# A change to a kernel

A Trainium2 kernel in raw Bass. Each change is traced through the code before it is run; then its result is given, and at the end why.

## The inputs

From the reference program:

~~~python
D_MODEL = 1024
BATCH = 1
SEQ = 512
DEPTH = 2
N_MEM = 256
EPS = 1e-6
SC_WIDTH = D_MODEL // 2
SC_GROUPS = 8
CONV_K = 3
POOL_WIDTH = D_MODEL // 2
POOL_WINDOWS = (2, 4, 8, 16)
POOL_GROUP = POOL_WIDTH // len(POOL_WINDOWS)
EVEN_IN = 3 * SC_WIDTH + POOL_WIDTH
EVEN_MIX = SC_WIDTH + POOL_WIDTH
ML_HEADS = 4
ML_HEAD_DIM = 128
ML_WIDTH = ML_HEADS * ML_HEAD_DIM
ML_CHUNK = 64
MLA_HEADS = 8
QK_NOPE = 64
QK_ROPE = 32
V_DIM = 64
Q_LORA = 384
KV_LORA = 256
MLA_WIDTH = MLA_HEADS * V_DIM
Q_BLOCK = 128
ROPE_THETA = 10000.0
ODD_SIZES = (ML_WIDTH, ML_WIDTH, ML_WIDTH, ML_WIDTH, 2 * ML_HEADS, Q_LORA, KV_LORA, QK_ROPE)
ODD_SPLIT = tuple(int(v) for v in np.cumsum(ODD_SIZES)[:-1])
ODD_IN = sum(ODD_SIZES)
ODD_MIX = ML_WIDTH + MLA_WIDTH
XA_HEADS = 4
XA_HEAD_DIM = 128
XA_WIDTH = XA_HEADS * XA_HEAD_DIM
FFN_HIDDEN = ((8 * D_MODEL + 3 * 256 - 1) // (3 * 256)) * 256
N_EVEN = (DEPTH + 1) // 2
N_ODD = DEPTH // 2
D_MIX = D_MODEL
N_DIRS = 2
DN_HEADS = 4
DN_DK = 128
def setup_inputs(seed=0):
    out = dict(first_inputs(seed))
    for name, value in second_inputs(seed + 1).items():
        if name != "x":
            out[name + "_2"] = value
    return out
def setup_inputs(seed=0):
    import zlib
    import numpy as np
    out = dict(_drawn_inputs(seed))
    spreads = {}
    factors = {'norm_xattn_g': 4.639,
     'mem_norm_g': 3.179,
     'od_q_norm_g': 8.0,
     'od_kv_norm_g': 6.548,
     'ffn1_norm_2': 3.444,
     'dn_norm_2': 19.439,
     'hy_f_freq_2': 8.0,
     'hy_norm_2': 13.217,
     'ffn2_norm_2': 5.882,
     'final_norm_2': 8.42}
    for name, (base, spread) in spreads.items():
        noise = np.random.default_rng([zlib.crc32(name.encode()), seed]).standard_normal(out[name].shape)
        drawn = base * np.exp(spread * noise) if base else spread * noise
        out[name] = __import__('jax').numpy.asarray(drawn.astype(out[name].dtype))
    for name, factor in factors.items():
        out[name] = (out[name] * factor).astype(out[name].dtype)
    return out
~~~

## The kernel

This version passes the check below. Parts that the changes do not touch are left out, as marked.

~~~python
from contextlib import ExitStack
import numpy as np
import concourse.bass as bass
from concourse import mybir
ALU = mybir.AluOpType
ACT = mybir.ActivationFunctionType
AX = mybir.AxisListType
F32 = mybir.dt.float32
F32R = mybir.dt.float32r
P = 128
S = 512
TC = S // P
D = 1024
KD = D // P
M_MEM = 256
# ... lines 16 to 18 left out
TILES = 16
EVEN_ORDER = [3, 2, 1, 0]
# ... lines 21 to 29 left out
    def __init__(self, kind, name="", gain="", src="", dest="", out="", chunks=0, n=0, c0=0, d0=0, k0=0,
                 nb=0, kc=0, upb=1, bpu=1, scale=1.0, layer=0, step=0, half=False, whole=False, first=0, hold=False):
        self.kind, self.name = kind, name
        self.gain = gain
        self.src, self.c0 = src, c0
        self.dest, self.d0 = dest, d0
# ... lines 36 to 39 left out
        self.nb, self.kc, self.upb, self.bpu = nb, kc, upb, bpu
        self.layer, self.step = layer, step
# ... lines 42 to 49 left out
def linear(name, nblocks, kc, upb=1, bpu=1, out="fm", **kw):
# ... lines 51 to 63 left out
def schedule():
    stages = []
# ... lines 66 to 100 left out
    for st in stages:
        st.reader = reader
        if st.kind == "norm" and st.src == "X":
            reader = st
        st.plain = plain
        st.late = st.kind == "norm" and st.src == "X"
        st.fused = st.gain == "ffn1n0"
        st.own, st.early, st.turned = st.n, 0, 0
        plain += st.kind == "latent"
        if st.kind in ("norm", "rms"):
# ... lines 111 to 117 left out
        st.opens = st.kind == "linear" and prev is not None and prev.late
# ... lines 119 to 122 left out
        elif st.kind not in ("silu_qk", "rope", "net", "prep"):
# ... lines 124 to 126 left out
        st.next_unit = u
        st.u0, st.b0, st.h0, st.nrm, st.ffn = u, b, h, norms, ffns
        st.sq0, st.su0, st.sa0 = squared, summed, added
        st.paired = st.kind in ("norm", "rms") and st.src in ("X", "HY")
        st.alone = st.late and st.own == st.n
        st.nth = seen.get(st.kind, 0)
# ... lines 133 to 156 left out
    for n, st in enumerate(hyenas):
        st.nrm_hy = n
        joined = stages[stages.index(st) + 1]
        joined.joins = st
        st.joined_by = joined
    for st in stages:
        st.n_blocks = b
        st.last = st.kind == "linear" and st.u0 + st.nu == u
# ... lines 165 to 169 left out
def units_plain(w, kc=None):
    kc = w.shape[0] // P
# ... lines 172 to 182 left out
def pack_weights(t, stages):
    even = [c * P for c in EVEN_ORDER]
    units = []
    for st in stages:
# ... lines 187 to 314 left out
def hyena_constants():
# ... lines 316 to 320 left out
    feats = np.concatenate([t, np.cos(ang), -np.sin(ang)], 1).astype(f32)
# ... lines 322 to 337 left out
def const_columns():
# ... lines 339 to 345 left out
    rot = np.zeros((P, P), np.float32)
# ... lines 347 to 359 left out
def build(nc, wall, xT, memT, params, consts, pos, poolw, params2, consts2, feats, decays, mats, filters, out):
    stages, n_units = schedule()
# ... lines 362 to 366 left out
    with ctx:
# ... lines 368 to 384 left out
        def sem(name):
            return ctx.enter_context(nc.semaphore(name))
# ... lines 387 to 392 left out
        RAW = [place(f"RAW{i}", [P, TILES * P]) for i in range(2)]
        WH = [place(f"WH{i}", [P, TILES * P], F32R) for i in range(2)]
        WL = [place(f"WL{i}", [P, TILES * P], F32R) for i in range(2)]
        mem_at = top[0]
        MEM = place("MEM", [P, KD, M_MEM])
        PAR = place("PAR", [P, n_par])
        CON = place("CON", [P, n_const])
        ONES = place("ONES", [P, P])
        EPSC = place("EPSC", [P, 1])
        T = place("T", [P, 2, S])
        SQ = place("SQ", [P, 2, S])
# ... lines 404 to 423 left out
        EV_S = put("EV_S", [P, 2, S])
        EV_PD = put("EV_PD", [P, 4, S])
        POOLW = put("POOLW", [P, 4, P])
        MSQ = put("MSQ", [P, KD, M_MEM])
        put = arena(low)
        XQ = put("XQ", [P, XH, S])
# ... lines 430 to 435 left out
        OZ = put("OZ", [P, 18, S])
        MV = put("MV", [P, TC, S])
        QM = put("QM", [96, 8, S])
        KM = put("KM", [96, 8, S])
        VM = put("VM", [P, TC, S])
        LSQ = place("LSQ", [P, 2, S], at=low + 4 * S * (18 + 4 + 8))
        MPT = OZ[:, 0:5, :].rearrange("p a b -> p (a b)")
        QR = put("QR", [P, 2, S])
        MP = place("MP", [P, TC, S], at=put.at[0] - 4 * 2 * S)
        MS = place("MS", [P, 3, TC], at=put.at[0] + 4 * 2 * S)
        COS = place("COS", [P, S], at=put.at[0])
        SIN = place("SIN", [P, S], at=put.at[0] + 4 * S)
# ... lines 448 to 459 left out
        POSI = place("POSI", [P, S], mybir.dt.int32, at=low)
        ANG = place("ANG", [P, 4, S], at=low + 4 * S)
        DEST = {"XQ": XQ, "OZ": OZ, "MV": MV, "QM": QM, "KM": KM, "VM": VM, "QR": QR}
# ... lines 463 to 465 left out
        rot = CON[:, ccol["rot"][0]:ccol["rot"][0] + P]
# ... lines 467 to 475 left out
        ACC = ctx.enter_context(nc.psum_tensor("ACC", [P, 4, S], F32))
        MIX = ctx.enter_context(nc.psum_tensor("MIX", [P, 4, S], F32))
# ... lines 478 to 483 left out
        fin_var = sem("fin_var")
# ... lines 485 to 491 stand in the diff
        unit_done = sem("unit_done")
        block_done = sem("block_done")
# ... lines 494 to 521 left out
        mem_dve = sem("mem_dve")
# ... lines 523 to 533 stand in the diff
        ma_exp = sem("ma_exp")
# ... lines 535 to 548 left out
        ml_ssq = sem("ml_ssq")
# ... lines 550 to 556 stand in the diff
        dn_sq = sem("dn_sq")
# ... lines 558 to 593 left out
        dn_upd = sem("dn_upd")
# ... lines 595 to 601 stand in the diff
        hy_arg = sem("hy_arg")
        hy_sin = sem("hy_sin")
# ... lines 604 to 611 stand in the diff
        kf_fd = sem("kf_fd")
# ... lines 613 to 627 left out
        def periods(eng, st, body):
            n = -(-st.nb // (2 * st.bpu))
            lo = 1 if st.opens else 0
# ... lines 631 to 637 stand in the diff
                for i in range(lo, hi):
                    body(i)
            for i in range(max(hi, lo), n):
# ... lines 641 to 648 left out
        def in_period(st, i):
            per = 2 * st.bpu
            return range(min(per, st.nb - i * per) if isinstance(i, int) else per)
        hyena_out = [st for st in stages if st.joins]
        latent = [st for st in stages if st.kind == "latent"][0]
        def unit_of(st, i, j):
# ... lines 655 to 660 stand in the diff
            return MIX[:, 2, :] if h < 3 else ACC[:, 3 if after_cells % 2 == 0 else 0, :]
        def bank_order(st, n):
            turned = n % 2 and hyena_out[st.layer].b0 % 2
            return (2, 3, 0, 1) if turned else (0, 1, 2, 3)
        def causal_scores(h):
            one, two = 2 * (h % 2), 2 * (h % 2) + 1
# ... lines 667 to 669 left out
        def done_after(st, i, j):
            n, add = unit_of(st, i, (j // st.bpu + 1) * st.upb)
            return n + add
        pcol2, n_par2 = param2_columns()
        ccol2, cvals2 = const2_columns()
        PAR2 = place("PAR2", [P, n_par2], at=mem_at)
        CON2 = place("CON2", [P, cvals2.shape[1]], at=mem_at + (4 * n_par2 + 31) // 32 * 32)
# ... lines 677 to 694 left out
        WMLP = put("WMLP", [64, 192])
# ... lines 696 to 726 left out
        WF = place("WF", [P, 2, 2, S], at=x_at)
        DEC = place("DEC", [P, 4, S], at=x_at + 4 * 4 * S)
# ... lines 729 to 738 left out
        FEAT = place("FEAT", [33, S], at=(nc.sbuf_usable_end - 4 * S) // 32 * 32)
# ... lines 740 to 745 left out
        def _(sp):
            sp.dma_start(PAR[:], params).then_inc(par_landed, 16)
            sp.dma_start(RAW[0][:, 0:8 * P], wall[0:1, :, 0:8 * P]).then_inc(half_landed, 16)
            sp.dma_start(X[:, 0:2, :], xT[:, 0:2, :]).then_inc(x_landed[0], 16)
            sp.dma_start(RAW[0][:, 8 * P:], wall[0:1, :, 8 * P:]).then_inc(w_landed[0], 16)
            sp.dma_start(X[:, 2:4, :], xT[:, 2:4, :]).then_inc(x_landed[1], 16)
            sp.dma_start(X[:, 4:8, :], xT[:, 4:8, :]).then_inc(x_landed[2], 16)
            def load(st, i, j):
                n, add = unit_of(st, i, j)
                if isinstance(i, int) and n + add == 0:
                    return
# ... lines 757 to 768 stand in the diff
                    L = st.layer
                    for h in range(4):
                        sp.wait_ge(dn_at, 4 * L + h + 1)
# ... lines 772 to 776 left out
                    sp.wait_ge(blocks_sent, 512 * (L + 1))
                    sp.dma_start(BG[0:64], blocks_in[0:64]).then_inc(blocks_landed, 16)
                    sp.dma_start(BA[64:128], blocks_in[64:128]).then_inc(blocks_landed, 16)
                    sp.wait_ge(blocks_solved, L + 1)
                    sp.dma_start(blocks_out, BX[:]).then_inc(solved_sent, 16)
                    sp.wait_ge(solved_sent, 16 * (L + 1))
                    sp.wait_ge(dn_zero, 3 * L + 3)
                    for p in range(2):
                        for b in range(4):
                            rows = slice(32 * b, 32 * b + 32)
                            for d, dst in ((0, XI), (1, XIT)):
                                src = blocks_out.rearrange("(d b p m) r x -> d b p r m x", d=2, b=4, p=2)[d, b, p]
                                sp.dma_start(dst[rows, d, 8 * p:8 * p + 8, rows], src).then_inc(solved_landed[p], 16)
                if st.kind == "hyena":
                    sp.wait_ge(kf_k, 2 * st.layer + 2)
                if st.kind == "linear":
                    periods(sp, st, lambda i: [load(st, i, j) for j in range(len(in_period(st, i)) * st.upb // st.bpu)])
            for k in range(KD // 2):
                sp.wait_ge(out_ready, k + 1)
                sp.dma_start(out[:, 2 * k:2 * k + 2, :], X[:, 2 * k:2 * k + 2, :]).then_inc(out_done, 16)
            sp.wait_ge(out_done, 16 * KD // 2)
        @block.gpsimd
        def _(pool):
# ... lines 800 to 815 stand in the diff
                    pool.dma_start(FWK[:].rearrange("p a b c d -> p (a b c d)"), mats[:, 0:2048]).then_inc(kf_fwd, 16)
# ... lines 817 to 845 left out
# ... lines 846 to 863 stand in the diff
                    pool.tensor_scalar(WF[64:P, :, 1, :], WF[64:P, :, 0, :], -1.0, None, ALU.mult).then_inc(kf_grown, 1)
        @block.tensor
        def _(pe):
# ... lines 867 to 870 left out
            def keep_clock(bank, n):
                for _ in range(n):
                    pe.matmul(bank[:, 0:P], ONES[:], ONES[:], start=True, stop=True)
            def pe_linear(st):
# ... lines 875 to 877 left out
                def period(i):
# ... lines 879 to 886 left out
                    for j in in_period(st, i):
                        b = i * bpp + (st.b0 + j)
                        pair = (st.b0 + j) % 2
                        first_block = st.opens and isinstance(i, int) and i == j == 0
# ... lines 891 to 896 stand in the diff
                            slot = n % 2
                            first_unit = isinstance(i, int) and n + add == 0
                            if first_unit:
                                pe.wait_ge(half_lo, 1)
                            else:
                                pe.wait_ge(w_lo, n + add + 1)
# ... lines 903 to 947 left out
                            if j % st.bpu == st.bpu - 1:
                                last.then_inc(unit_done, 1)
                        if st.name == "od_rest" and (i, j) == (1, 0):
# ... lines 951 to 956 stand in the diff
# ... lines 957 to 1039 left out
            def pe_norm(st):
# ... lines 1041 to 1047 stand in the diff
                    sum_paired(st)
# ... lines 1049 to 1073 left out
            def memory_scale():
# ... lines 1075 to 1081 stand in the diff
                        pooled_group(at, g)
            def pooled_group(at, g):
                pe.wait_ge(pooled, at + 1)
                pe.matmul(MIX[:, g, :], POOLW[:, g, :], EV_PD[:, at, :], start=True, stop=True).then_inc(pool_ready, 1)
            def pe_xattn(st):
                o = st.nth * XH
                def scores(h):
                    if h < 2:
                        pe.wait_ge(block_done, st.b0 - 1 + h)
                    if h >= 2:
                        pe.wait_ge(xs_exp, o + h - 1)
                    for tc in range(TC):
                        dst = ACC[:, 2 * (h % 2):2 * (h % 2) + 2, :].rearrange("p a (b n) -> p (a b) n", b=2)[:, tc]
# ... lines 1095 to 1428 left out
                signal_spectrum(1, 0, (0, 1)).then_inc(hy_sp, 1)
# ... lines 1430 to 1436 stand in the diff
                    rhs, rows = T[0:64, 1, :], 64
                pe.matmul(MIX[0:64, 1, :], WMLP[0:rows, 64 * st.step:64 * st.step + 64], rhs, start=True, stop=True)\
                    .then_inc(hy_lin, 1)
            def pe_hyena(st):
# ... lines 1441 to 1471 left out
                inverse(2 * L)
# ... lines 1473 to 1489 stand in the diff
                        n = P * (tc + 1)
# ... lines 1491 to 1601 left out
            for st in stages:
                {"linear": pe_linear, "norm": pe_norm, "rms": pe_norm, "mem": lambda st: None, "latent": lambda st: None,
                 "even": pe_even, "xattn": pe_xattn, "rope": lambda st: None, "mla": pe_mla, "mlstm": pe_mlstm,
                 "net": pe_net, "prep": pe_prep, "silu_qk": lambda st: None, "delta": pe_delta, "hyena": pe_hyena}[st.kind](st)
# ... lines 1606 to 1618 stand in the diff
                        b = i * (2 * st.bpu) + (st.b0 + j)
                        pair = (st.b0 + j) % 2
                        for q in range(st.upb):
# ... lines 1622 to 1641 stand in the diff
                                act.wait_ge(unit_done, st.u0)
                                late_hi(st.feeds, c, c + 2)
                            act.wait_ge(block_done, b + 1)
                            square_pair(st.feeds, c // 2)
                        if st.name == "od_rest" and (i, j) == (0, 0):
# ... lines 1647 to 1652 stand in the diff
                        if st.out in ("conv5", "conv3"):
                            act.wait_ge(block_done, b + 1)
                            for m in range(2):
                                ch = i * 4 + (2 * (st.first + j) + m)
                                dst = DEST[st.dest][:, bass.ds(ch, 1), :].rearrange("p a n -> p (a n)")
# ... lines 1658 to 1665 left out
                        if st.out == "even" and j == 0:
                            act.wait_ge(unit_done, done_after(st, i, j))
# ... lines 1668 to 1777 left out
            def copy_turned(st, h):
# ... lines 1779 to 1782 left out
                act.activation(XPT[:, h % 2, :, :], MIX[:, 0:2, :], ACT.Copy).then_inc(xs_copied, 1)
            def act_mem(st):
                hi_chunks(st.h0, range(KD), M_MEM)
            def latent_squares():
                act.wait_ge(block_done, [st.b0 for st in stages if st.name == "od_rest"][0])
# ... lines 1788 to 1790 left out
                act.activation(T[:, 1, :], OZ[:, 2, :], ACT.Square).then_inc(sq_ready, 1)
# ... lines 1792 to 1795 left out
            def act_latent(st):
                act.wait_ge(unit_done, st.next_unit)
                act.wait_ge(norm_done, st.plain + 1)
# ... lines 1799 to 1805 stand in the diff
            def memory_root():
# ... lines 1807 to 1813 left out
            def act_prep(st):
                L = st.layer
                if st.step == 1:
                    act.wait_ge(silu_done, 2 * L + 1)
                    for m in range(4):
                        dst = SQ[:] if m == 0 else SQ6[:, 2 * m - 2:2 * m, :]
                        act.activation(dst, DQ[:, 2 * m:2 * m + 2, :], ACT.Square).then_inc(dn_sq, 1)
# ... lines 1821 to 1843 left out
            def act_delta(st):
# ... lines 1845 to 1847 left out
                def decays(h):
# ... lines 1849 to 1960 left out
            def act_hyena(st):
                L = st.layer
                for o in range(2):
                    n = 2 * L + o
                    if o:
                        for half in (1, 0):
                            act.wait_ge(hy_zt, 4 * L + 4 - half)
                            act.activation(ZT[:, 2 * half:2 * half + 2, :], MIX[:, 2 * half:2 * half + 2, :], ACT.Copy).then_inc(hy_ztc, 1)
# ... lines 1969 to 1976 left out
                split_hi(st.next_unit + 1, 0, 0)
            def act_rope(st):
                if st.step == 0:
                    return
# ... lines 1981 to 1996 stand in the diff
                                           scale=96.0 ** -0.5, accum_out=MS[:, 1, tc:tc + 1])
                        if tc == 1:
                            a.then_inc(ma_freed, 1)
                    a.then_inc(ma_exp, 1)
                    if h:
                        copy_causal(h - 1, 2)
                    if h >= 3 and h % 2:
                        hi_chunks(st.h0 + h // 2 - 1, [4 + h // 2 - 1])
                for part in range(3):
                    copy_causal(7, part)
                hi_chunks(st.h0 + 3, [7])
# ... lines 2008 to 2052 left out
            act.activation(WH[0][:, 0:8 * P], RAW[0][:, 0:8 * P], ACT.Copy).then_inc(half_hi, 1)
            for st in stages:
                {"linear": act_linear, "norm": act_norm, "rms": act_rms, "mem": act_mem, "latent": act_latent,
                 "even": act_even, "xattn": act_xattn, "rope": act_rope, "mla": act_mla, "mlstm": act_mlstm,
                 "net": act_net, "prep": act_prep, "silu_qk": act_silu_qk, "delta": act_delta, "hyena": act_hyena}[st.kind](st)
        @block.vector
# ... lines 2059 to 2067 stand in the diff
                scale = RS_OD if st.name[:3] == "od_" else RS[:]
                scale2 = scale.unsqueeze(1).to_broadcast([P, 2, S])
# ... lines 2070 to 2076 stand in the diff
                    v.wait_ge(fin_gain, 1)
# ... lines 2078 to 2084 stand in the diff
                        pair = (st.b0 + j) % 2
                        for q in range(st.upb):
                            if st.bpu == 1 or j % st.bpu == 0:
                                n, add = unit_of(st, i, j * st.upb + q if st.bpu == 1 else j // st.bpu)
                                if st.out == "conv5" or st.opens and isinstance(i, int) and i == 0:
                                    continue
                                if st.half and isinstance(i, int) and i == j == 0:
# ... lines 2092 to 2099 stand in the diff
                        if st.opens and isinstance(i, int) and i == j == 0:
                            split_lo(st.u0 + 2, 0, i)
                            v.wait_ge(scale_ready, st.norm.nrm + 1)
                            step(v.tensor_copy(scale, MIX[:, 1, :]))
                        two = ACC[:, 2 * pair:2 * pair + 2, :]
                        off = i * (2 * st.bpu) + (j + (st.first if st.out == "fm" else 0))
                        if st.out in ("conv5", "conv3"):
                            taps = (0, 1, 3, 4) if st.out == "conv5" else (0, 2)
                            mid = 2 if st.out == "conv5" else 1
                            cv = i * 2 + (12 * st.layer + (6 if st.out == "conv3" else 0) + st.first + j + 1)
# ... lines 2110 to 2116 stand in the diff
                                    ch = i * 4 + (2 * (st.first + j) + m)
                                    sh = k - mid
                                    to = slice(max(0, -sh), S - max(0, sh))
                                    fr = slice(max(0, sh), S - max(0, -sh))
                                    w = PAR2[:, bass.ds(ch + (pcol[f"{st.out}{st.layer}"][0] + 12 * k), 1)]
                                    dst = DEST[st.dest][:, bass.ds(ch, 1), to].rearrange("p a n -> p (a n)")
# ... lines 2123 to 2128 left out
                        elif st.out == "fm" and st.half and isinstance(off, int) and off == st.nb - 1:
                            v.tensor_tensor(DEST[st.dest][:, 2 * off, :], two[:, 0, :], scale, ALU.mult).then_inc(block_done, 1)
                        elif st.out == "fm" and st.scaled:
                            v.tensor_tensor(DEST[st.dest][:, bass.ds(off * 2, 2), :], two, scale2, ALU.mult).then_inc(block_done, 1)
# ... lines 2133 to 2138 left out
                        elif st.out == "fm":
                            v.tensor_copy(DEST[st.dest][:, bass.ds(off * 2, 2), :], two).then_inc(block_done, 1)
                        elif st.out == "fm_mem":
                            v.tensor_copy(XK[:, bass.ds(off * 2, 2), :], two[:, :, 0:M_MEM]).then_inc(block_done, 1)
                        elif st.out == "tm_mem":
                            v.tensor_copy(XV[:, :, bass.ds(off * 256, 256)],
                                          ACC[:, 2 * pair, :].rearrange("p (b n) -> p b n", b=2)).then_inc(block_done, 1)
                        elif st.out == "tm" and st.scaled:
                            v.tensor_tensor(DEST[st.dest][:, :, bass.ds(off * 256, 256)],
                                            two.rearrange("p a (b n) -> p (a b) n", b=2),
                                            RN[:, 4, :].unsqueeze(2).to_broadcast([P, TC, 256]), ALU.mult).then_inc(block_done, 1)
# ... lines 2150 to 2159 stand in the diff
                            if st.feeds and 2 * off < st.feeds.early:
                                v.wait_ge(block_done, b + 1)
# ... lines 2162 to 2166 left out
                        elif st.out == "ffn":
                            f = i * 2 + (st.ffn * KF + j)
                            v.tensor_tensor(SG[:], two[:, 0, :], scale, ALU.mult).then_inc(gate_ready, 1)
                            if not (isinstance(i, int) and f < 2):
                                v.wait_ge(hid_ready, f - 1)
                            v.tensor_tensor(T[:, j, :], two[:, 1, :], scale, ALU.mult).then_inc(block_done, 1)
                            v.wait_ge(block_done, b + 1)
# ... lines 2174 to 2197 left out
                        elif st.out == "even":
# ... lines 2199 to 2201 left out
                            v.tensor_tensor(EV_XB[:, i:i + 1, :], two[:, 1:2, :], one, ALU.mult).then_inc(block_done, 1)
                            v.wait_ge(block_done, b + 1)
# ... lines 2204 to 2207 left out
                                v.tensor_tensor(MSQ[:, 0:4, :], MSQ[:, 0:4, :], MSQ[:, 4:8, :], ALU.add).then_inc(mem_dve, 1)
# ... lines 2209 to 2215 stand in the diff
                    if c < n and h0 + c >= 2:
# ... lines 2217 to 2219 left out
                    if c:
                        v.wait_ge(h_hi, h0 + c)
                        v.tensor_tensor(HL[:, dests[c - 1], 0:width], T[:, (h0 + c - 1) % 2, 0:width],
                                        HH[:, dests[c - 1], 0:width], ALU.subtract).then_inc(h_ready, 1)
# ... lines 2224 to 2316 left out
            def pooled_values(at):
# ... lines 2318 to 2320 left out
                for d in range(g + 1):
                    sh = 1 << d
                    dst = EV_S[:, d % 2, :]
# ... lines 2324 to 2360 left out
            def dve_even(st):
                v.wait_ge(block_done, st.b0)
                def lo(c):
# ... lines 2364 to 2381 left out
            def dve_xattn(st):
# ... lines 2383 to 2400 left out
                def lo(c):
                    v.wait_ge(h_hi, st.h0 + c + 1)
                    v.tensor_tensor(HL[:, c, :], T[:, (st.h0 + c) % 2, :], HH[:, c, :], ALU.subtract).then_inc(h_ready, 1)
# ... lines 2404 to 2414 left out
                lo(0)
                for c in range(1, XH):
                    chunk(c)
# ... lines 2418 to 2424 stand in the diff
                    step(v.tensor_scalar(ANG[:, 1, :], ANG[:, 0, :], TURN, quarter, ALU.mult, ALU.add))
                    step(v.tensor_scalar(ANG[:, 1, :], ANG[:, 1, :], ROUND, None, ALU.add))
                    step(v.tensor_scalar(ANG[:, 1, :], ANG[:, 1, :], ROUND, None, ALU.subtract))
                    step(v.scalar_tensor_tensor(ANG[:, dst, :], ANG[:, 1, :], -PI2[0], ANG[:, 0, :], ALU.mult, ALU.add))
                    step(v.scalar_tensor_tensor(ANG[:, dst, :], ANG[:, 1, :], -PI2[1], ANG[:, dst, :], ALU.mult, ALU.add))
                    step(v.scalar_tensor_tensor(ANG[:, dst, :], ANG[:, 1, :], -PI2[2], ANG[:, dst, :], ALU.mult, ALU.add))
# ... lines 2431 to 2451 stand in the diff
                        if tc == 1:
# ... lines 2453 to 2462 left out
                def pair(c):
# ... lines 2464 to 2481 left out
            def dve_mlstm(st):
# ... lines 2483 to 2504 left out
                def statistics(part, heads):
                    v.wait_ge(ml_ssq, heads[-1] + 1)
                    cols = lambda k: cell_columns(k, heads)
# ... lines 2508 to 2603 left out
            def dve_delta(st):
# ... lines 2605 to 2696 left out
                v.tensor_tensor(GT[:, 9, 0], BETA[:, 0], ELG[:, 0], ALU.mult)
# ... lines 2698 to 2704 stand in the diff
                    decayed_filters(1, q)
# ... lines 2706 to 2850 left out
def kernel(**inputs):
# ... lines 2852 to 2854 left out
    stages, _ = schedule()
# ... lines 2856 to 2869 left out
    args = [nc.dram_tensor(n, a.shape, mybir.dt.from_np(a.dtype), kind="ExternalInput").ap() for n, a in arrays.items()]
    args.append(nc.dram_tensor("y", (P, KD, S), F32, kind="ExternalOutput").ap())
# ... lines 2872 to 2875 left out
~~~

## The check

Each version is built for the chip and then run in the instruction-level simulator with its race detector on. The run must end, and the outputs must be finite and agree with the reference within bounds. A version can fail by a data race, a semaphore race, a deadlock, NaN or inf, wrong values, a read of memory that it has not written, or a refusal by the build. The simulator fills memory that was never written with NaN and refuses most reads of bytes that still belong to an earlier tile.

## Change 1, to the kernel above

~~~diff
--- before.py
+++ after.py
@@ -485,7 +485,10 @@
         fin_root = sem("fin_root")
         half_lo = sem("half_lo")
         x_landed = [sem(f"x_landed{i}") for i in range(3)]
-        mem_landed = sem("mem_landed")
+        side_landed = sem("side_landed")
+        MEM_IN, POS_IN, PAR2_IN = 32, 48, 80
+        net_in = lambda layer: PAR2_IN + 96 * layer + 32
+        filters_in = lambda layer: PAR2_IN + 96 * layer + 96
         w_landed = [sem(f"w_landed{i}") for i in range(2)]
         w_hi = sem("w_hi")
         w_lo = sem("w_lo")
@@ -523,11 +526,11 @@
         mem_pe = sem("mem_pe")
         out_ready = sem("out_ready")
         out_done = sem("out_done")
-        pos_landed = sem("pos_landed")
         angle_ready = sem("angle_ready")
         rope_act = sem("rope_act")
         rotated = sem("rotated")
         rope_done = sem("rope_done")
+        nope_copied = sem("nope_copied")
         ma_scores = sem("ma_scores")
         ma_max = sem("ma_max")
         ma_freed = sem("ma_freed")
@@ -550,7 +553,6 @@
         ml_var = sem("ml_var")
         ml_root = sem("ml_root")
         ml_diag = sem("ml_diag")
-        par2_landed = sem("par2_landed")
         cv_center = sem("cv_center")
         cv_done = sem("cv_done")
         silu_done = sem("silu_done")
@@ -595,7 +597,6 @@
         dn_s = sem("dn_s")
         dn_o = sem("dn_o")
         dn_oc = sem("dn_oc")
-        hy_w = sem("hy_w")
         hy_m = sem("hy_m")
         hy_mi = sem("hy_mi")
         hy_lin = sem("hy_lin")
@@ -604,8 +605,6 @@
         hy_zero = sem("hy_zero")
         x_out = sem("x_out")
         x_back = sem("x_back")
-        kf_dec = sem("kf_dec")
-        kf_w = sem("kf_w")
         kf_grown = sem("kf_grown")
         kf_fwd = sem("kf_fwd")
         kf_f = sem("kf_f")
@@ -631,7 +630,7 @@
             hi = n - 1 if st.last or st.nb % (2 * st.bpu) else n
             for i in range(lo):
                 body(i)
-            if hi - lo > 2 and st.out != "even" and st.name != "od_rest":
+            if hi - lo > 2 and not unrolled(st):
                 with eng.Fori(lo, hi) as i:
                     body(i)
             else:
@@ -655,6 +654,18 @@
             return st.u0 + j, i * (2 * st.upb)
         cell_h0 = [st.h0 for st in stages if st.kind == "mlstm"][0]
         after_cells = [st.b0 for st in stages if st.name == "od_out"][0]
+        unit_tiles = []
+        for st in stages:
+            if st.kind == "linear":
+                for j in range(st.nu):
+                    unit_tiles.append(2 * (st.kc - 8 * (st.upb - 1)) if st.upb > 1 and j % st.upb == st.upb - 1 else
+                                      2 * st.kc if st.bpu == 1 and st.kc < 8 else TILES)
+        def unit_columns(n, add, st):
+            if isinstance(add, int):
+                return P * unit_tiles[n + add]
+            return P * max(unit_tiles[n:min(st.u0 + st.nu + 2, n_units):2 * st.upb])
+        nope_blocks = [b for st in stages if st.out == "nope" for b in (st.b0, st.b0 + 1)]
+        unrolled = lambda st: st.out == "even" or st.name in ("od_rest", "kv_nope", "kv_v")
         def cell_columns(k, heads):
             return LN[:, k, :].rearrange("p (c h) -> p c h", c=TC)[:, :, heads[0]:heads[-1] + 1]
         def head_sums(h):
@@ -757,12 +768,8 @@
                 if not (isinstance(i, int) and n + add < 2):
                     sp.wait_ge(w_hi, n + add - 1)
                     sp.wait_ge(w_lo, n + add - 1)
-                tiles = TILES
-                if st.upb > 1 and j % st.upb == st.upb - 1:
-                    tiles = 2 * (st.kc - 8 * (st.upb - 1))
-                elif st.bpu == 1 and st.kc < 8:
-                    tiles = 2 * st.kc
-                sp.dma_start(RAW[n % 2][:, 0:tiles * P], wall[bass.ds(n + add, 1), :, 0:tiles * P])\
+                cols = unit_tiles[n] * P
+                sp.dma_start(RAW[n % 2][:, 0:cols], wall[bass.ds(n + add, 1), :, 0:cols])\
                     .then_inc(w_landed[n % 2], 16)
             for st in stages:
                 if st.kind == "delta":
@@ -800,16 +807,16 @@
             pool.wait_ge(x_landed[1], 16)
             pool.dma_start(CON[:], consts).then_inc(con_landed, 16)
             pool.wait_ge(w_landed[1], 16)
-            pool.dma_start(MEM[:], memT).then_inc(mem_landed, 16)
-            pool.dma_start(POOLW[:], poolw).then_inc(mem_landed, 16)
+            pool.dma_start(MEM[:], memT).then_inc(side_landed, 16)
+            pool.dma_start(POOLW[:], poolw).then_inc(side_landed, 16)
             for st in stages:
                 if st.kind == "rope" and st.step == 0:
                     pool.wait_ge(block_done, st.b0)
-                    pool.dma_start(POSI[:], pos).then_inc(pos_landed, 16)
+                    pool.dma_start(POSI[:], pos).then_inc(side_landed, 16)
                 if st.kind == "linear" and st.name == "ffn1_gu":
                     pool.wait_ge(block_done, st.b0)
-                    pool.dma_start(PAR2[:], params2).then_inc(par2_landed, 16)
-                    pool.dma_start(CON2[:], consts2).then_inc(par2_landed, 16)
+                    pool.dma_start(PAR2[:], params2).then_inc(side_landed, 16)
+                    pool.dma_start(CON2[:], consts2).then_inc(side_landed, 16)
                 if st.kind == "delta":
                     l = st.layer
                     pool.wait_ge(block_done, st.b0)
@@ -846,18 +853,18 @@
                 if st.kind == "net" and st.step == 0:
                     l = st.layer
                     pool.wait_ge(block_done, st.b0 - 8)
-                    pool.dma_start(WMLP[:], filters[l][:, 0:192]).then_inc(hy_w, 16)
-                    pool.dma_start(FEAT[:], feats).then_inc(hy_w, 16)
+                    pool.dma_start(WMLP[:], filters[l][:, 0:192]).then_inc(side_landed, 16)
+                    pool.dma_start(FEAT[:], feats).then_inc(side_landed, 16)
                     pool.dma_start(x_kept, X[:]).then_inc(x_out, 16)
                     pool.wait_ge(x_out, 16 * (l + 1))
                     pool.wait_ge(h_ready, st.reader.h0 + KD)
                     pool.wait_ge(sq_ready, st.reader.sq0 + KD // 2)
                     wout = filters[l][:, 192:].rearrange("p (b o n) -> p b o n", b=2, o=2)
-                    pool.dma_start(DEC[:], decays).then_inc(kf_dec, 16)
+                    pool.dma_start(DEC[:], decays).then_inc(side_landed, 16)
                     for k in range(2):
-                        pool.dma_start(WF[0:64, :, k, :], wout[:, 0]).then_inc(kf_w, 16)
-                    pool.dma_start(WF[64:P, :, 0, :], wout[:, 1]).then_inc(kf_w, 16)
-                    pool.wait_ge(kf_w, 48 * (l + 1))
+                        pool.dma_start(WF[0:64, :, k, :], wout[:, 0]).then_inc(side_landed, 16)
+                    pool.dma_start(WF[64:P, :, 0, :], wout[:, 1]).then_inc(side_landed, 16)
+                    pool.wait_ge(side_landed, filters_in(l))
                     pool.tensor_tensor(WF[64:P, :, 0, :], WF[64:P, :, 0, :], grow[64:P].unsqueeze(1).to_broadcast([64, 2, S]), ALU.mult)\
                         .then_inc(kf_grown, 1)
                     pool.wait_ge(kf_grown, 2 * l + 1)
@@ -891,6 +898,8 @@
                         second_block = st.opens and isinstance(i, int) and i == 0 and j == 1
                         if not (isinstance(i, int) and b < 2):
                             pe.wait_ge(block_done, b - 1)
+                        if isinstance(i, int) and b - 2 in nope_blocks:
+                            pe.wait_ge(nope_copied, nope_blocks.index(b - 2) + 1)
                         for q in range(st.upb):
                             ju = j * st.upb + q if st.bpu == 1 else j // st.bpu
                             n, add = unit_of(st, i, ju)
@@ -951,6 +960,13 @@
                             latent_sums()
                         if st.name == "od_rest" and (i, j) == (2, 0):
                             latent_scales()
+                        if (st.name, j) == ("uq_nope", 1):
+                            pe.matmul(MIX[0:32, 2, :], rot[0:32, 0:32], OZ[0:32, 5, :], start=True, stop=True).then_inc(rotated, 1)
+                        if (st.name, j) == ("kv_nope", 0):
+                            pe.wait_ge(block_done, st.b0)
+                            for m in range(2):
+                                mm = pe.matmul(MIX[:, m, :], rot, QR[:, m, :], start=True, stop=True)
+                            mm.then_inc(rotated, 1)
                         if st.out == "even" and (i, j) == (2, 0):
                             memory_sums()
                         if st.out == "even" and (i, j) == (3, 0):
@@ -1041,7 +1057,7 @@
                 if st.src == "HY":
                     return
                 if st.gain == "ffn1n0":
-                    pe.wait_ge(par2_landed, 32)
+                    pe.wait_ge(side_landed, PAR2_IN)
                 if st.paired and not st.late:
                     if st.gain == "final2":
                         keep_clock(MIX[:, 2, :], 15)
@@ -1075,7 +1091,7 @@
                 pe.wait_ge(mem_dve, 2)
                 pe.matmul(MIX[:, 1, 0:M_MEM], ONES[:], DIAG[:, 0:M_MEM], start=True, stop=True).then_inc(mem_pe, 1)
             def pe_even(st):
-                pe.wait_ge(mem_landed, 32)
+                pe.wait_ge(side_landed, MEM_IN)
                 pe.wait_ge(mem_dve, 3)
                 for at, g in enumerate(EVEN_ORDER):
                     if g:
@@ -1430,7 +1446,7 @@
             def pe_net(st):
                 n = 3 * st.layer + st.step
                 if st.step == 0:
-                    pe.wait_ge(hy_w, 32 * (st.layer + 1))
+                    pe.wait_ge(side_landed, net_in(st.layer))
                     rhs, rows = FEAT[:], 33
                 else:
                     pe.wait_ge(hy_sin, n)
@@ -1473,17 +1489,16 @@
                 next_spectrum(2 * L + 1)
                 inverse(2 * L + 1)
             def pe_mla(st):
-                pe.wait_ge(block_done, st.b0)
-                for m in range(2):
-                    pe.matmul(MIX[:, m, :], rot, QR[:, m, :], start=True, stop=True).then_inc(rotated, 1)
-                pe.matmul(MIX[0:32, 2, :], rot[0:32, 0:32], OZ[0:32, 5, :], start=True, stop=True).then_inc(rotated, 1)
-                keep_clock(ACC[:, 0, :], 13)
+                assert st.b0 % 2 == 0
+                pe.wait_ge(block_done, st.b0 - 1)
+                pe.wait_ge(nope_copied, 4)
                 def scores(h):
                     if h == 0:
-                        pe.wait_ge(rope_done, 2)
-                        pe.wait_ge(rope_act, 2)
+                        pe.wait_ge(rope_act, 3)
+                    if h == 1:
+                        pe.wait_ge(block_done, st.b0)
                     if h == 4:
-                        pe.wait_ge(rope_done, 3)
+                        pe.wait_ge(rope_act, 4)
                     if h >= 2:
                         pe.wait_ge(ma_exp, h - 1)
                     for tc in (3, 2, 0, 1):
@@ -1606,13 +1621,14 @@
         @block.scalar
         def _(act):
             step = Steps(act, act_step)
-            def split_hi(n, add, i):
+            def split_hi(n, add, i, st=None):
                 if n >= n_units and isinstance(add, int):
                     return
                 act.wait_ge(w_landed[n % 2], add * 8 + 16 * (n // 2 + 1))
                 if not (isinstance(i, int) and n + add < 2):
                     act.wait_ge(unit_done, n + add - 1)
-                act.activation(WH[n % 2][:], RAW[n % 2][:], ACT.Copy).then_inc(w_hi, 1)
+                cols = unit_columns(n, add, st)
+                act.activation(WH[n % 2][:, 0:cols], RAW[n % 2][:, 0:cols], ACT.Copy).then_inc(w_hi, 1)
             def act_linear(st):
                 def period(i):
                     for j in in_period(st, i):
@@ -1622,20 +1638,20 @@
                             if st.bpu == 1 or j % st.bpu == 0:
                                 n, add = unit_of(st, i, j * st.upb + q if st.bpu == 1 else j // st.bpu)
                                 if st.out == "conv5":
-                                    split_hi(n + 2, add, i)
+                                    split_hi(n + 2, add, i, st)
                                     continue
                                 if st.half and isinstance(i, int) and i == j == 0:
                                     continue
                                 if st.opens and isinstance(i, int) and i == 0:
                                     if j == 0:
-                                        split_hi(n + 2, add, i)
+                                        split_hi(n + 2, add, i, st)
                                     continue
                                 if (st.joins or st.name == "od_out") and i == 0:
                                     if j == 0:
-                                        split_hi(n + 2, add, i)
+                                        split_hi(n + 2, add, i, st)
                                     continue
                                 if not st.hold and not (st.last and isinstance(i, int) and n + add + 1 >= n_units):
-                                    split_hi(n + 1, add, i)
+                                    split_hi(n + 1, add, i, st)
                         if st.feeds and b < st.b0 + st.nb - 1:
                             c = 2 * (b - st.b0)
                             if c < st.feeds.early:
@@ -1647,6 +1663,14 @@
                             latent_squares()
                         if st.name == "od_rest" and (i, j) == (1, 1):
                             latent_roots()
+                        if (st.name, j) == ("kv_nope", 1):
+                            key_roped()
+                        if st.name == "kv_v":
+                            query_roped(j)
+                        if st.out == "nope":
+                            act.wait_ge(unit_done, done_after(st, i, j))
+                            dst = DEST[st.dest][0:64, 4 * j:4 * j + 4, :].rearrange("p (m e) n -> p m e n", e=2)
+                            act.activation(dst[:, :, 1, :], ACC[64:128, 2 * pair:2 * pair + 2, :], ACT.Copy).then_inc(nope_copied, 1)
                         if st.out == "ffn":
                             act.wait_ge(gate_ready, i * 2 + (st.ffn * KF + j + 1))
                             act.activation(SG[:], SG[:], ACT.Silu).then_inc(silu_ready, 1)
@@ -1799,7 +1823,7 @@
                 for c in range(5):
                     act.activation(HH[:, c, :], OZ[:, c, :], ACT.Copy).then_inc(h_hi, 1)
             def memory_squares():
-                act.wait_ge(mem_landed, 32)
+                act.wait_ge(side_landed, MEM_IN)
                 for half in range(2):
                     a = act.activation(MSQ[:, 4 * half:4 * half + 4, :], MEM[:, 4 * half:4 * half + 4, :], ACT.Square)
                 a.then_inc(mem_act, 1)
@@ -1981,16 +2005,22 @@
                 act.wait_ge(angle_ready, 2)
                 act.activation(SIN[:], ANG[:, 2, :], ACT.Sin)
                 act.activation(COS[:], ANG[:, 3, :], ACT.Sin).then_inc(rope_act, 1)
-            def act_mla(st):
+            def key_roped():
                 act.wait_ge(rope_done, 1)
                 act.activation(KM[64:96, :, :], SQ[0:32, 0, :].unsqueeze(1).to_broadcast([32, 8, S]), ACT.Copy).then_inc(rope_act, 1)
+            def query_roped(m):
+                act.wait_ge(rope_done, m + 2)
+                for j in range(4):
+                    a = act.activation(QM[64:96, 4 * m + j, :], QR[32 * j:32 * j + 32, m, :], ACT.Copy)
+                a.then_inc(rope_act, 1)
+            def act_mla(st):
                 for h in range(8):
                     if h:
                         copy_causal(h - 1, 0)
                         copy_causal(h - 1, 1)
                         act.wait_ge(ma_turned, 3 * h)
                     else:
-                        act.wait_ge(rope_done, 3)
+                        act.wait_ge(rope_act, 4)
                     act.wait_ge(ma_max, h + 1)
                     for tc in (1, 3, 2, 0):
                         a = act.activation(MP[:, tc, 0:P * (tc + 1)], causal_scores(h)[tc], ACT.Exp, bias=MS[:, 0, tc:tc + 1],
@@ -2059,9 +2089,10 @@
         def _(v):
             step = Steps(v, dve_step)
             fin = Steps(v, fin_step)
-            def split_lo(n, add, i):
+            def split_lo(n, add, i, st=None):
                 v.wait_ge(w_hi, n + add + 1)
-                v.tensor_tensor(WL[n % 2][:], RAW[n % 2][:], WH[n % 2][:], ALU.subtract).then_inc(w_lo, 1)
+                cols = unit_columns(n, add, st)
+                v.tensor_tensor(WL[n % 2][:, 0:cols], RAW[n % 2][:, 0:cols], WH[n % 2][:, 0:cols], ALU.subtract).then_inc(w_lo, 1)
             def dve_linear(st):
                 per = {"ffn": 2, "even": 7, "conv5": 14, "conv3": 6}.get(st.out, 0)
                 n0 = step.n + st.opens
@@ -2070,7 +2101,7 @@
                 if st.name == "od_in":
                     v.wait_ge(rope_act, 1)
                 if st.feeds and st.feeds.fused:
-                    v.wait_ge(par2_landed, 32)
+                    v.wait_ge(side_landed, PAR2_IN)
                     final, second = PAR[:, pcol["final"][0]:pcol["final"][0] + KD], PAR2[:, pcol["ffn1n0"][0]:pcol["ffn1n0"][0] + KD]
                     v.tensor_tensor(FG[:, 1, :], final, final, ALU.mult)
                     v.tensor_tensor(FG[:, 0, :], final, second, ALU.mult).then_inc(fin_gain, 1)
@@ -2078,7 +2109,7 @@
                 if st.name[0] == "b" and st.name[2:] == "out":
                     v.wait_ge(x_back, 16 * (int(st.name[1]) + 1))
                 def period(i):
-                    if not (st.opens and isinstance(i, int) and i == 0) and st.out != "even" and st.name != "od_rest":
+                    if not (st.opens and isinstance(i, int) and i == 0) and not unrolled(st):
                         step.n = i * per + n0
                     for j in in_period(st, i):
                         b = i * (2 * st.bpu) + (st.b0 + j)
@@ -2092,8 +2123,14 @@
                                     continue
                                 if (st.joins or st.name == "od_out") and i == 0 and j == 0:
                                     continue
+                                if st.name == "kv_v" and j == 1:
+                                    continue
                                 if not st.hold and not (st.last and isinstance(i, int) and n + add + 1 >= n_units):
-                                    split_lo(n + 1, add, i)
+                                    split_lo(n + 1, add, i, st)
+                        if (st.name, j) == ("kv_nope", 0):
+                            key_rope()
+                        if (st.name, j) in (("kv_nope", 1), ("kv_v", 0)):
+                            query_rope(int(st.name == "kv_v"))
                         if st.feeds and b >= st.b0 + 2 and not (st.bpu == 2 and j == 3):
                             add_pair(st.feeds, b - st.b0 - 1)
                         v.wait_ge(unit_done, done_after(st, i, j))
@@ -2110,7 +2147,7 @@
                             v.tensor_tensor(CVT[:, j], two, scale2, ALU.mult).then_inc(block_done, 1)
                             if st.out == "conv5" and i * 2 + j:
                                 n, add = unit_of(st, i, j)
-                                split_lo(n + 2, add, i)
+                                split_lo(n + 2, add, i, st)
                             v.wait_ge(cv_center, cv)
                             for k in taps:
                                 for m in range(2):
@@ -2150,10 +2187,11 @@
                         elif st.out == "tm":
                             v.tensor_copy(DEST[st.dest][:, :, bass.ds(off * 256, 256)],
                                           two.rearrange("p a (b n) -> p (a b) n", b=2)).then_inc(block_done, 1)
+                            if st.name == "kv_v" and j == 1:
+                                split_lo(st.u0 + st.nu, 0, i)
                         elif st.out == "nope":
                             dst = DEST[st.dest][0:64, 4 * off:4 * off + 4, :].rearrange("p (m e) n -> p m e n", e=2)
-                            v.tensor_copy(dst[:, :, 0, :], two[0:64])
-                            v.tensor_copy(dst[:, :, 1, :], two[64:128]).then_inc(block_done, 1)
+                            v.tensor_copy(dst[:, :, 0, :], two[0:64]).then_inc(block_done, 1)
                         elif st.out == "resid":
                             x2 = X[:, bass.ds(off * 2, 2), :]
                             v.scalar_tensor_tensor(x2, two, st.scale, x2, ALU.mult, ALU.add).then_inc(block_done, 1)
@@ -2209,7 +2247,7 @@
                             if i == 2:
                                 memory_diagonal()
                 periods(v, st, period)
-                if st.out != "even" and st.name != "od_rest":
+                if not unrolled(st):
                     step.n = n0 + per * st.nb // (2 * st.bpu)
             def chunks(h0, n, produce, dests, width=S):
                 for c in range(n + 1):
@@ -2418,7 +2456,7 @@
                     lo(c)
             def dve_rope(st):
                 if st.step == 0:
-                    v.wait_ge(pos_landed, 16)
+                    v.wait_ge(side_landed, POS_IN)
                     step(v.tensor_copy(ANG[:, 0, :], POSI[:]))
                     step(v.tensor_scalar(ANG[:, 0, :], ANG[:, 0, :], freq, None, ALU.mult))
                 for dst, quarter in [((2, 0.0), (3, 0.25))[st.step]]:
@@ -2431,21 +2469,19 @@
                     step(v.tensor_scalar(ANG[:, dst, :], ANG[:, dst, :], quarter * 2 * np.pi, PI_IN, ALU.add, ALU.min))
                     step(v.tensor_scalar(ANG[:, dst, :], ANG[:, dst, :], -PI_IN, None, ALU.max))
                 v.tensor_copy(RN[:, 5, 0:1], EPSC[:]).then_inc(angle_ready, 1)
-            def dve_mla(st):
+            def key_rope():
                 v.wait_ge(rope_act, 1)
-                v.wait_ge(rotated, 3)
+                v.wait_ge(rotated, 1)
                 step(v.tensor_tensor(T[0:32, 0, :], OZ[0:32, 5, :], COS[0:32, :], ALU.mult))
                 step(v.tensor_tensor(T[0:32, 1, :], MIX[0:32, 2, :], SIN[0:32, :], ALU.mult))
                 v.tensor_tensor(SQ[0:32, 0, :], T[0:32, 0, :], T[0:32, 1, :], ALU.add).then_inc(rope_done, 1)
-                v.wait_ge(rope_done, 1)
-                for m in range(2):
-                    step(v.tensor_tensor(T[:, 0, :], QR[:, m, :], COS[:], ALU.mult))
-                    step(v.tensor_tensor(T[:, 1, :], MIX[:, m, :], SIN[:], ALU.mult))
-                    for j in range(4):
-                        r = slice(32 * j, 32 * j + 32)
-                        a = v.tensor_tensor(QM[64:96, 4 * m + j, :], T[r, 0, :], T[r, 1, :], ALU.add)
-                    a.then_inc(rope_done, 1)
-                    v.wait_ge(rope_done, m + 2)
+            def query_rope(m):
+                v.wait_ge(rotated, 2)
+                v.wait_ge(rope_done, m + 1)
+                step(v.tensor_tensor(T[:, 0, :], QR[:, m, :], COS[:], ALU.mult))
+                step(v.tensor_tensor(T[:, 1, :], MIX[:, m, :], SIN[:], ALU.mult))
+                v.tensor_tensor(QR[:, m, :], T[:, 0, :], T[:, 1, :], ALU.add).then_inc(rope_done, 1)
+            def dve_mla(st):
                 def maximum(h):
                     v.wait_ge(ma_scores, 2 * h + 1)
                     for tc in (3, 2, 0, 1):
@@ -2698,7 +2734,7 @@
                 v.tensor_tensor(GT[:, 9, 1], BETA[:, 1, ::-1], ELG[:, 1, ::-1], ALU.mult)
                 v.tensor_copy(GT[:, 10, 0], EL[:, 0])
                 step(v.tensor_copy(GT[:, 10, 1], EL[:, 1, ::-1]))
-                v.wait_ge(kf_dec, 16 * (L + 1))
+                v.wait_ge(side_landed, filters_in(L))
                 for q in range(4):
                     decayed_filters(0, q)
                 for q in range(4):
~~~

### Trace

1. The hunks in diff order.
   - Semaphores: `mem_landed`, `pos_landed`, `par2_landed`, `hy_w`, `kf_dec` and `kf_w` become one `side_landed` with thresholds 32, 48, 80, `net_in` and `filters_in`. `nope_copied` is new.
   - `unit_tiles`/`unit_columns` narrow the RAW→WH/WL splits, and `load` takes its width from them. `unrolled` now names kv_nope and kv_v too.
   - Pool: every side DMA increments `side_landed`.
   - PE: `nope_copied` guards the ACC banks. The rotation matmuls (MIX 0, 1, 2) move into uq_nope and kv_nope. `pe_mla` gets new waits.
   - ACT: upper-half nope copies, `key_roped`, `query_roped`.
   - DVE: `key_rope`, `query_rope`, a late `split_lo` in kv_v, half of the nope copy removed.

2. Narrowed splits. Could WH/WL miss columns that PE reads? The removed `tiles` formula in `load` had the same two cases as `unit_tiles`, so columns beyond the new width were not freshly loaded before either. With a symbolic `add`, the maximum runs over `n`, `n + 2*upb`, ... up to `st.u0 + st.nu + 2`, which covers `n+1` and `n+2` of the last trip. Closed by `max(unit_tiles[n:min(...):2 * st.upb])`.

3. Nope evacuation. DVE reads `two[0:64]` while ACT reads `ACC[64:128, 2*pair:2*pair+2]`: same banks, quadrants 0-1 against 2-3. The Trainium skill's PSUM page says different quadrants of one bank may be accessed at once. Destination shapes are [64, 2, 512] on both sides. `nope_blocks` has four entries if each stage has two blocks. PE may overwrite a pair only after `nope_copied >= nope_blocks.index(b - 2) + 1`, values 1 to 4, and `pe_mla` waits for 4. Reuse is guarded.

4. Rotations. uq_nope j=1 gives `rotated` 1. kv_nope j=0 waits `block_done >= st.b0`, so QR is there, and gives 2 on its last matmul. `key_rope` waits 1; `query_rope` waits 2. The in-place write `QR[:, m, :]` follows PE's QR read by `rotated` 2 and DVE's own read by the `step` calls. T is reused only after `rope_done >= m + 1`. What else used MIX 2 just before uq_nope stands in left-out lines.

5. Counts for `rope_act`: COS/SIN 1, key 2, query 0 is 3, query 1 is 4. Scores of head 0 need the key and query heads 0-3: wait 3. Head 4 waits 4. MP lies over QR, COS and SIN: `at=put.at[0] - 4 * 2 * S`, four S wide. ACT writes MP only after `rope_act >= 4`, and that implies `rope_done >= 3`, so DVE has read COS and SIN and ACT's QR copies are complete.

6. ACC at the start of MLA. `assert st.b0 % 2 == 0` puts the last kv_v block in pair 1. Head 0 uses banks 0 and 1, which `block_done >= st.b0 - 1` frees. DVE's `query_rope(1)` stands before that evacuation, so its MIX 1 read is behind that count. Head 1 waits `st.b0`.

7. Is there a cycle? ACT in kv_nope j=1 waits for `rope_done` 1, which DVE gives in kv_nope j=0 after uq_nope's matmul. ACT in kv_v j=1 waits for `rope_done` 3, given by DVE in kv_v j=0 before its `unit_done` wait; DVE's `split_lo` there needs only ACT's j=0 `split_hi`. The next unit's `split_lo` moves behind the j=1 evacuation, and PE needs that unit only later. With `bpu == 1` the target `st.u0 + st.nu` equals the skipped `n + 1`. The stage's arguments are left out. No cycle shows.

8. `side_landed` totals. MEM and POOLW give 32, POSI 48, PAR2 and CON2 80. Layer 0: WMLP and FEAT 112, DEC 128, three WF loads 176. Layer 1 ends at 272. `net_in(0)` = 112, `filters_in(0)` = 176, `net_in(1)` = 208, `filters_in(1)` = 272. The totals agree.

9. Can a later group fill an earlier threshold? POSI is issued behind `block_done >= st.b0` of the rope stage, whose position is left out; its buffer lies in the arena of the even stage, which points to a place after `pe_even`. PAR2 follows ffn1_gu's `block_done`, where DVE has passed its `POS_IN` wait if rope comes earlier. Layer 1 follows Pool's own `pool.wait_ge(side_landed, filters_in(l))`. These group boundaries look closed.

10. Inside a net group: Pool issues WMLP and FEAT on `side_landed`, then x_kept on `x_out`, waits `x_out`, `h_ready` and `sq_ready`, and issues DEC on `side_landed`. Does anything say that WMLP and FEAT have landed before DEC starts? `x_out` counts only the x_kept DMA. `h_ready` and `sq_ready` of the reader norm concern an earlier stage and do not read FEAT or WMLP. PE's wait is what observes them, and Pool does not wait on PE's net.

11. Values: with `side_landed` at 80, WMLP gives 96. DEC's 16 can make 112 while FEAT has none, or partial increments can mix. `pe.wait_ge(side_landed, net_in(st.layer))` then passes and `rhs = FEAT[:]` is read unlanded. The removed `hy_w` could reach 32 only through its own two DMAs. Does the shared Pool queue order them? The skill's DMA page says completion on a queue is not an order between DMAs, and that two DMAs in flight on one semaphore can meet a threshold meant for the first. A long x_kept transfer in between makes the bad timing unlikely but is no order. This stays open.

12. The `filters_in` waits count every DMA of the group, so they are sound. Only `net_in` is a partial threshold with later unordered increments on the same semaphore.

13. Weighing: the moved rope and nope work is fenced, and the widths agree. The one fault found is the `net_in` wait, which DEC or WF increments can meet in place of FEAT's. Values would probably be right in simulated time, so the detector's semaphore check would be the first to object. If it takes one Pool queue's completions as ordered, `x_out` would cover FEAT and the version would pass. The forecast is a semaphore race at `net_in(0)`.

Verdict before the run: it fails with a semaphore race (chance of passing: 42 in 100).

### Result

The version passed the check. It also gave the right result on a Trainium2 chip.

## Why change 1 passed

A near version failed with a data race:

~~~text
RaceCondition: Single-core race (core 0)
WRITE(MP_96) without proper synchronization with prior op READ(QR_95) which is Activation instruction #218, but this WRITE is only synchronized with Activation instructions through #217.
Prior Instruction I-14506 : ACT Activation wait:S[rope_done]>=3 out=[dt.float32@QM_91_set+264192:[[4096, 32], [1, 512]]] in=[dt.float32@QR_95_set+512:[[1024, 32], [1, 512]], 0, 1, 0] func=ActivationFunctionType.Copy 
[cut]
~~~

From that version to this one:

~~~diff
--- before.py
+++ after.py
@@ -2020,4 +2020,6 @@
                         copy_causal(h - 1, 1)
                         act.wait_ge(ma_turned, 3 * h)
+                    else:
+                        act.wait_ge(rope_act, 4)
                     act.wait_ge(ma_max, h + 1)
                     for tc in (1, 3, 2, 0):
~~~

The easiest place to break is memory reuse in `act_mla`. `MP` is placed at `put.at[0] - 4 * 2 * S`, the start of `QR`, so `MP[:, 1]` lies on `QR[:, 1]`. The first exponential of head 0 writes `tc` 1. The moved `query_roped(1)` still reads `QR` there.

`ma_max` does not cover that read. It follows the scores of head 0, for which PE waits only `rope_act` 3, reached when `query_roped(0)` ends. The near version had only this chain. Its message fits: Activation instruction #218 reads `QR_95_set+512`, which is m = 1, j = 0, and writes offset 264192 = 64·4096 + 4·512, which is `QM[64:96, 4]`. The `MP_96` write was synchronized only through #217. In the printed order the copy just before `query_roped(1)` is the `split_hi` of kv_v j = 1, which DVE's late `split_lo` waits for through `w_hi` before it gives `ma_max`. The version here adds `act.wait_ge(rope_act, 4)` in the `else` branch. That count comes after the last copy of `query_roped(1)`, and the run accepts the order. In the earlier kernel `act.wait_ge(rope_done, 3)` stood there, and the `QR` readers were PE and DVE, not ACT.

The deciding rule, that a ScalarE read needs proper synchronization before a later ScalarE instruction overwrites its bytes, comes from the message. The Trainium skill's PSUM page calls the ScalarE queue strict FIFO. Whether the near version would harm a chip is not run.

The trace in hindsight. Step 5 reached the real risk and its line. The forecast went wrong in steps 10 and 11. "`x_out` counts only the x_kept DMA" is true of the number but not of what it proves. Pool issues `WMLP`, `FEAT` and `x_kept` in turn, then runs `pool.wait_ge(x_out, 16 * (l + 1))` before it issues `DEC`.

The Trainium skill's DMA page says that on SWDGE all 16 engines post the increment, and that each increment is strongly ordered after every earlier write of that engine. So the full `x_out` count puts the `WMLP` and `FEAT` data and increments first, and `net_in` cannot be filled by `DEC`. Step 11 used only the page's warning about two DMAs in flight on one semaphore; the wait takes this case out of it. Step 13 named the escape and did not follow it.

Step 12 is false for the same reason: the later `DEC` and `WF` increments that it calls unordered stand behind the `x_out` wait. `MEM_IN`, `POS_IN` and `PAR2_IN` are partial thresholds too, and their later increments stand behind Pool's `block_done` waits.

To carry over. When side DMAs of the Pool queue are merged onto one semaphore, look between the groups for a full-count wait on a later DMA of that queue before calling a threshold ambiguous. When a reader moves to another engine, check that the wait before the bytes are reused counts that reader's last instruction, even on the writer's own engine.
